# A change to a kernel

A Trainium2 kernel in Tile. Each change is traced through the code before it is run; then its result is given, and at the end why.

## The inputs

From the reference program:

~~~python
D_MODEL = 1024
BATCH = 1
SEQ = 512
DEPTH = 1
CHUNK = 64
BAND_CHUNKS = 9
ATTN_HEADS = 8
HEAD_DIM = 64
ATTN_WIDTH = ATTN_HEADS * HEAD_DIM
POOL_WINDOWS = (2, 4, 8, 16)
POOL_GROUPS = len(POOL_WINDOWS)
POOL_WIDTH = D_MODEL // 2
POOL_GROUP_DIM = POOL_WIDTH // POOL_GROUPS
MAX_REL_DIST = 256
N_REL = 2 * MAX_REL_DIST + 1
D_FF = 2816
CONV_WIDTH = 3
N_BRANCH = 2
IN_WIDTH = 3 * ATTN_WIDTH + POOL_WIDTH + N_BRANCH * D_MODEL
EPS = 1e-6
D_MIX = D_MODEL
D_PLE = 256
DA = D_MIX // 2
HA = 4
DA_V = DA // HA
DA_QK = DA_V // 2
DB = D_MIX - DA
HB = 16
DB_H = DB // HB
D_IN = 3 * DA + 3 * DB
GRID_W = 64
WIN_R = 8
WIN_C = 16
Q_COLS = 16
K_COLS = 32
ROPE_THETA = 10000.0
Q_BLOCK = 128
NEG = -1e30
N_GROUPS = 4
EXPERTS_PER_GROUP = 8
N_EXPERTS = N_GROUPS * EXPERTS_PER_GROUP
TOP_K = 2
D_EXPERT = 512
MOE_BLOCK = 128
_drawn_inputs = setup_inputs
def setup_inputs(seed=0):
    out = dict(first_inputs(seed))
    for name, value in second_inputs(seed + 1).items():
        if name != "x":
            out[name + "_2"] = value
    return out
def setup_inputs(seed=0):
    import zlib
    import numpy as np
    out = dict(_drawn_inputs(seed))
    spreads = {}
    factors = {'b_gate': 7.363,
     'rel_bias': 3.162,
     'conv_b': 3.314,
     'g_mix_2': 3.873,
     'g_qa_2': 4.955,
     'g_ka_2': 4.646,
     'lam_q1_2': 3.019,
     'g_sub_2': 5.012,
     'g_qb_2': 8.0,
     'g_kb_2': 8.0,
     'rpb_2': 5.716,
     'g_ffn_2': 3.219,
     'g_plg_2': 32.985,
     'g_ple_2': 35.725}
    for name, (base, spread) in spreads.items():
        noise = np.random.default_rng([zlib.crc32(name.encode()), seed]).standard_normal(out[name].shape)
        drawn = base * np.exp(spread * noise) if base else spread * noise
        out[name] = __import__('jax').numpy.asarray(drawn.astype(out[name].dtype))
    for name, factor in factors.items():
        out[name] = (out[name] * factor).astype(out[name].dtype)
    return out
~~~

## The kernel

This version passes the check below. Parts that the changes do not touch are left out, as marked.

~~~python
import math
from collections import deque
from contextlib import ExitStack
import numpy as np
import concourse.bacc as bacc
import concourse.bass as bass
import concourse.tile as tile
from concourse import bass_utils, mybir
F32 = mybir.dt.float32
F32R = mybir.dt.float32r
AF = mybir.ActivationFunctionType
OP = mybir.AluOpType
AX = mybir.AxisListType
PSUM = bass.MemoryType.PSUM
P = 128
S = 512
D = 1024
KC = D // P
D_FF = 2816
NF = D_FF // P
NEG = -1e30
EPS = 1e-6
LAM_INIT = 0.8 - 0.6 * math.exp(-0.3 * 0)
N_EXP = 32
SLOTS = 64
RING_A, RING_B, ONCE = 8, 4, 4
# ... lines 27 to 35 stand in the diff
def _tiles(w, order):
    k, n = w.shape
    t = w.reshape(k // P, P, n // P, P)
    ks = np.array([a for a, _ in order])
    ms = np.array([b for _, b in order])
    t = t[ks, :, ms, :]
    t = t.reshape(-1, 8, P, P).transpose(0, 2, 1, 3)
    return np.ascontiguousarray(t.reshape(-1, P, 8 * P))
def _m_major(k, ms):
    return [(kk, m) for m in ms for kk in range(k)]
def _k_major(k, ms):
    return [(kk, m) for kk in range(k) for m in ms]
_COLS = {}
def _col_layout():
    at = 0
# ... lines 51 to 59 left out
def _cst_layout():
    at = 0
    for name, n in (
        ("ident", 128), ("tri", 128), ("iota64", 64), ("invc", 64), ("b64", 8),
# ... lines 64 to 69 left out
def _constants():
    f = np.float32
    c = {}
    c["ident"] = np.eye(P, dtype=f)
# ... lines 74 to 88 left out
def _na_index():
    r, cl, kr, kc = np.meshgrid(np.arange(8), np.arange(16), np.arange(8), np.arange(32), indexing="ij")
    res = []
    for j in (0, 1, 3):
        c = 16 * j + cl
        cs = np.clip(c - 8, 0, 48)
# ... lines 95 to 102 left out
def _layout(inputs):
# ... lines 104 to 108 left out
    pT = a["p_2"][0, 0].T
    L["pT"] = np.ascontiguousarray(pT.reshape(2, P, S).transpose(1, 0, 2))
    def cols(v):
        return v.reshape(-1, P).T
# ... lines 113 to 115 left out
    parts = {
# ... lines 117 to 120 left out
        "gsub": cols(a["g_sub_2"][0]), "gqb": cols(np.tile(a["g_qb_2"][0], 4)), "gkb": cols(np.tile(a["g_kb_2"][0], 4)),
# ... lines 122 to 138 left out
    ao, po = a["w_attn_out"][0], a["w_pool_out"][0]
# ... lines 140 to 142 left out
    at = []
# ... lines 144 to 146 left out
    at = []
# ... lines 148 to 160 left out
def _r(ap):
    return ap.bitcast(F32)
# ... lines 163 to 171 left out
def _drain(gen):
    for _ in gen:
        pass
class Prog:
    def __init__(self, tc, A, ctx, stop=None):
        self.tc, self.nc, self.A, self.ctx, self.stop = tc, tc.nc, A, ctx, stop
        nc = self.nc
        self.cp = ctx.enter_context(tc.tile_pool(name="cp", bufs=1))
        self.base = ExitStack()
        self.ring = self.base.enter_context(tc.tile_pool(name="ring", bufs=4))
        self.hls = [self.base.enter_context(tc.tile_pool(name="hl", bufs=2))]
        self.nk = self.base.enter_context(tc.tile_pool(name="nk", bufs=2))
# ... lines 184 to 197 left out
        self.ident = self.cst("ident")
        self.ones = self.cp.tile([P, P], F32, name="ones")
# ... lines 200 to 207 left out
    def psum(self, mm, at):
        if self.psx is not None:
            self.psx.close()
        self.psx = ExitStack()
        self.n_mm = mm
        self.pd = self.psx.enter_context(self.tc.tile_pool(name=f"pd{mm}", bufs=mm, space=PSUM))
        self.pa = self.psx.enter_context(self.tc.tile_pool(name=f"pa{mm}", bufs=at, space=PSUM))
    def name(self, s):
        self.n += 1
        return f"{s}_{self.n}"
    def ps(self, tag="mm", shape=(P, S)):
        pool = self.pd if tag == "mm" else self.pa
        return pool.tile(list(shape), F32, tag=tag, name=self.name(tag))
    def stream(self, name, fine=0):
        ap = self.A[name]
        raws, halves = {}, {}
        def load(i):
            if i not in raws:
                raws[i] = self.ring.tile([P, 1024], F32, tag="raw", name=self.name("raw"))
                for s in (slice(0, 512), slice(512, 1024)) if i < fine else (slice(0, 1024),):
                    self.nc.sync.dma_start(raws[i][:, s], ap[i][:, s])
            return raws[i]
        def half(i, pin=False):
            if i not in halves:
                halves[i] = self.split_w(load(i), i < fine, pin)
            return halves[i]
# ... lines 234 to 240 left out
        tile_of.load = load
        tile_of.half = half
        return tile_of
    def split_w(self, raw, fine=False, pin=False):
        hl = self.hls[self.nhl // 2 % len(self.hls)]
        self.nhl += 1
        hi = hl.tile([P, 8, P], F32R, tag="wh", name=self.name("wh"))
        lo = hl.tile([P, 8, P], F32R, tag="wl", name=self.name("wl"))
        h2, l2 = hi.rearrange("p a b -> p (a b)"), lo.rearrange("p a b -> p (a b)")
        for s in (slice(0, 512), slice(512, 1024)) if fine else (slice(0, 1024),):
            i = self.nc.scalar.copy(h2[:, s], raw[:, s])
            j = self.nc.vector.tensor_sub(l2[:, s], raw[:, s], _r(h2)[:, s])
            if pin:
# ... lines 254 to 259 stand in the diff
        mm(out, w[0], x[1], start=False, stop=False)
        mm(out, w[1], x[0], start=False, stop=last)
    def dense(self, w, x, jobs, group=1, hooks=None, spare=0):
        jobs, tags = list(jobs), ["mm"] * min(group, self.n_mm) + ["at"] * (max(group - self.n_mm, 0) + spare)
        while jobs:
            now, jobs = jobs[:group], jobs[group:]
            pss = [self.ps(tags.pop(0) if tags else "mm") for _ in now]
            for h, s in enumerate(HALVES if hooks else (FULL,)):
                for k in range(now[0][1]):
                    xk = [t[:, s] for t in x(k)]
                    for (t0, n, _), ps in zip(now, pss):
                        self.mm3(ps[:, s], w(t0 + k), xk, k == 0, k == n - 1)
                        yield 650.0
# ... lines 273 to 275 left out
            for (_, _, put), ps in zip(now, pss):
                put(ps)
    def dense_halves(self, w, x, jobs, hook):
        pss = [self.ps() for _ in jobs]
# ... lines 280 to 286 left out
    def dense_tok(self, w, x, t0, put):
        pv = [self.ps() for _ in range(3)] + [self.ps("at")]
        mm = self.nc.tensor.matmul
        for k in range(KC):
            wr = w.row(t0 + 4 * k, 4)
            for b in range(4):
                xh, xl = (t[:, b * P : (b + 1) * P] for t in x(k))
                mm(pv[b], xh, wr[0], start=k == 0, stop=False)
                mm(pv[b], xl, wr[0], start=False, stop=False)
                mm(pv[b], xh, wr[1], start=False, stop=k == KC - 1)
                yield 650.0
        for b in range(4):
            put(b, pv[b])
    def dense_pairs(self, w, x, t0, put, tags, hooks=(None, None)):
        mm = self.nc.tensor.matmul
        for h in range(2):
            pv = [self.ps(t) for t in tags[h]]
            for k in range(KC):
                wr = w.row(t0 + 4 * k, 4)
                for i, ps in enumerate(pv):
                    xh, xl = (t[:, (2 * h + i) * P : (2 * h + i + 1) * P] for t in x(k))
# ... lines 308 to 314 left out
    def split(self, src, hi, lo, scale=None):
# ... lines 316 to 322 left out
    def scaled(self, at, name, c, n=1):
# ... lines 324 to 326 left out
    def ssq(self, pool=None, acc=None):
        nc, pool = self.nc, pool or self.nk
        if acc is None:
            acc = pool.tile([P, S], F32, tag="sqacc", name=self.name("sqacc"), bufs=1)
        last = {}
        def add(chunk, c, s=FULL):
# ... lines 333 to 342 left out
            ps = self.ps("at")[:, : s.stop - s.start]
# ... lines 344 to 347 left out
    def ssq_cols(self, by_token):
        nc, sums, sqs = self.nc, {}, []
        def add(chunk, c, s):
            if c == 0:
                sums[s.start] = self.ps("at")
            n = s.stop - s.start
            if c % 2 == 0:
                sqs.append(self.nk.tile([P, S], F32, tag="sq", name=self.name("sq"), bufs=3))
# ... lines 356 to 366 left out
            ps = self.ps("at")
# ... lines 368 to 374 left out
    def rstd(self, out, ps, n, pool=None, exact=False, tmp=None, unit=1.0, pin=False, behind=False):
# ... lines 376 to 382 left out
        nc.scalar.activation(out, out, AF.Exp, scale=-0.5)
# ... lines 384 to 391 left out
    def bridge(self, h, src, g, resid, xh, xl, gname, add=None, between={}):
# ... lines 393 to 420 left out
        ps = self.ps("at")
# ... lines 422 to 424 left out
    def block1(self):
        tc, nc, A = self.tc, self.nc, self.A
        self.hlx, ctx, first = ExitStack(), ExitStack(), ExitStack()
        self.hls.append(self.hlx.enter_context(tc.tile_pool(name="hl2", bufs=2, side="right")))
        mid = first.enter_context(tc.tile_pool(name="mid1", bufs=4, side="right"))
        big = ctx.enter_context(tc.tile_pool(name="big1", bufs=3))
        wk = first.enter_context(tc.tile_pool(name="wk1", bufs=2))
# ... lines 432 to 435 left out
        def A_(tag, n, name):
            return wk.tile([P, n], F32, tag=tag, name=name, bufs=2)
        w = self.stream("w_in", 1)
        xh, xl = bigt("xh"), bigt("xl")
        xc = []
        warm = self.ps("at")
# ... lines 442 to 453 left out
        add, done = self.ssq()
# ... lines 455 to 468 left out
        _drain(self.dense(w, x, [(m * 8, KC, put_qk(m)) for m in range(8)], group=3))
        _drain(self.dense_tok(w, x, 64, lambda b, ps: nc.scalar.activation(v[:, b], ps, AF.Copy, scale=r1t[:, b : b + 1])))
# ... lines 471 to 488 left out
                sc = self.ps("at")
# ... lines 490 to 502 left out
        def attention():
            both, prs = [], {0: scores(0)}
            yield 4000.0
            for h in range(8):
# ... lines 507 to 509 left out
                pr, pTs = prs.pop(h), []
                for kb in range(4):
                    pt = self.ps("at")
# ... lines 513 to 515 left out
                    pT = A_(f"p{kb}", n, f"pT{h}_{kb}")
# ... lines 517 to 520 left out
                if h % 2:
                    po = self.ps("at")
# ... lines 523 to 530 left out
        hb = wk.tile([P, 16], F32, tag="hb", name="hb", bufs=1)
# ... lines 532 to 534 left out
        def put_u(g):
            def put(ps):
                W = POOL_W[g]
                up = wk.tile([P, 16 + S], F32, tag="up", name=f"up{g}")
# ... lines 539 to 541 left out
                while sh < W:
                    nxt = wk.tile([P, 16 + S], F32, tag="win", name=f"win{g}_{sh}")
# ... lines 544 to 559 left out
        def side():
# ... lines 561 to 565 left out
        _drain(fill)
        self.log_exp_set()
        ph, pl = midt("ph", F32R), midt("pl", F32R)
# ... lines 569 to 572 left out
            ps = self.ps("at")
# ... lines 574 to 586 left out
        for m in range(KC):
            for j, (hi, lo) in enumerate(((oh, ol), (ph, pl))):
                _drain(self.dense(w, lambda k: (hi[:, k], lo[:, k]), [(m * 8 + j * 4, 4, put_y(m, j))]))
# ... lines 590 to 593 left out
        add, done = self.ssq()
# ... lines 595 to 603 left out
        _drain(self.dense(w, y, jobs[:5], group=3))
# ... lines 605 to 611 left out
        self.xhl = lambda i: (xp.tile([P, KC, S], F32R, tag="xh", name=f"xh{i}"), xp.tile([P, KC, S], F32R, tag="xl", name=f"xl{i}"))
# ... lines 613 to 615 left out
    def ffn(self):
        tc, nc, A = self.tc, self.nc, self.A
        ctx = ExitStack()
        act = ctx.enter_context(tc.tile_pool(name="act2", bufs=12))
        wk = ctx.enter_context(tc.tile_pool(name="wk2", bufs=2))
        xh, xl = self.xhl(1)
        add, done = self.ssq_cols(False)
# ... lines 623 to 662 left out
        def put_f(half, m):
            def put(ps, s=FULL):
                if half == 0:
                    nc.scalar.copy(f[:, m], ps)
# ... lines 667 to 670 left out
        for half in range(2):
            jobs = [(m * 16 + j * 8, KC, put_up(m, j)) for m in range(half * 11, half * 11 + 11) for j in range(2)]
            for n, _ in enumerate(self.dense(wu, lambda k: (xh[:, k], xl[:, k]), jobs, group=3, hooks=None if half else hooks, spare=0 if half else 2)):
# ... lines 674 to 679 left out
            if not half:
                _drain(self.dense(wd, a, jobs, group=3))
        _drain(self.dense(wd, a, jobs[:6], group=3))
        self.gp = self.scaled(8, "nffnpost", -0.5 / D, 8)
        rp = self.rp = self.nk.tile([P, S], F32, tag="r", name="rfp")
        self.dense_halves(wd, a, jobs[6:], lambda: self.rstd(rp[:, HALVES[0]], donef(HALVES[0]), D))
        self.rstd(rp[:, HALVES[1]], donef(HALVES[1]), D)
        ctx.close()
    def ple(self, T, gp):
        nc = self.nc
        t = self.mp.tile([P, 4, D], F32, name="plew", tag="hnh")
        w, pT = t[:, 0:2].rearrange("p a (b c) -> p (a b) c", c=P), t[:, 2].rearrange("p (b s) -> p b s", s=S)
        nc.sync.dma_start(pT, self.A["pT"])
        for i in range(2):
            nc.sync.dma_start(t[:, i], self.A["w_ple"][i])
        yield
        self.pn = []
        sums = self.rple = T("rple", tag="xs", bufs=1, pool=gp)
        for m in range(KC):
            if m % 4 == 0:
# ... lines 700 to 706 stand in the diff
            else:
                sq = T(f"plq{m}")
                nc.scalar.activation(sq, ps, AF.Square)
# ... lines 710 to 716 stand in the diff
        tc, nc, A = self.tc, self.nc, self.A
        left, right, work, first = ExitStack(), ExitStack(), ExitStack(), ExitStack()
        pv = left.enter_context(tc.tile_pool(name="pv3", bufs=1))
        mid = left.enter_context(tc.tile_pool(name="mid3", bufs=2))
        op = work.enter_context(tc.tile_pool(name="op3", bufs=1))
        wk = work.enter_context(tc.tile_pool(name="wk3", bufs=2))
        xh, xl = self.xhl(2)
        add, done = self.ssq_cols(True)
        w = self.stream("w_in2")
        bridge = lambda h, between={}: self.bridge(h, self.f, self.gp, self.xT, xh, xl, "gmix", None, between)
        w.half(0)
        bridge(0, {0: lambda: w.half(1, True), 2: lambda: w.half(2, True)})
        oh, ol = ({1: op.tile([P, 4, S], F32R, name=n + "1")} for n in ("oh", "ol"))
        def midt(n, dt=F32):
            return mid.tile([P, 4, S], dt, tag="mid", name=n)
        def T(n, name, dt=F32):
            return hp[0].tile([P, n], dt, tag="t", name=name, bufs=5)
        def H(tag, name, bufs=2):
            return hp[0].tile([P, S], F32, tag=tag, name=name, bufs=bufs)
        def one(name, n=1, bufs=1):
            return wk.tile([P, n], F32, tag=name.split("_")[0], name=name, bufs=bufs)
        ropeg = wk.tile([P, 384], F32, tag="rope", name="rope", bufs=1)
# ... lines 739 to 742 left out
        c2 = -0.5 / D
        gqb = self.scaled(25, "gqb", 32.0 ** -0.5 * -0.5 / 32)
        gkb = self.scaled(26, "gkb", -0.5 / 32)
        turn = {}
        for i in range(2):
            g = ropeg[:, 256 + 64 * i : 320 + 64 * i]
            t = wk.tile([P, 2, 4, 64], F32, tag=f"turn{i}", name=f"turn{i}", bufs=1)
            for o in range(2):
                for f, c in ((0, 1.0), (1, 1.0 if o else -1.0)):
                    nc.vector.scalar_tensor_tensor(
                        t[:, f, :, 32 * o : 32 * o + 32], rope[:, f], c * (-0.5 if i else 0.5 * 64.0**-0.5) / 64,
                        g[:, 32 * (o ^ f) : 32 * (o ^ f) + 32].unsqueeze(1).to_broadcast([P, 4, 32]), OP.mult, OP.mult,
                    )
            turn[i] = t
        sums, r2t, ebs = one("sums", 4), one("r2t", 4), {n: one(f"eb{n}", 4) for n in (32, 64)}
# ... lines 758 to 763 left out
        def after0():
# ... lines 765 to 767 left out
            hp.append(first.enter_context(tc.tile_pool(name="hp3", bufs=2, side="right")))
# ... lines 769 to 773 left out
        waiting = deque()
        def heads(name, n, finish, tables=None):
            k = S // n
            v = lambda t: t.rearrange("p (h d) -> p h d", d=n)
            def put(h, pss):
# ... lines 779 to 791 left out
                for i, ps in enumerate(pss):
                    y = H("hy", f"y{name}{h}{i}", 3)
                    nc.vector.tensor_mul(v(y), v(ps), q[:, i * k : (i + 1) * k].unsqueeze(2).to_broadcast([P, k, n]))
                    if tables is not None:
                        cs, sn = (tables[:, f, 2 * h + i].unsqueeze(1).to_broadcast([P, k, n]) for f in range(2))
# ... lines 797 to 801 left out
                    waiting.append((finish, 2 * h + i, y))
            return put
        def turned(finish, b, y):
            pt = self.ps("at")
# ... lines 806 to 842 left out
        _drain(project([
# ... lines 844 to 856 left out
        def n_scores(c, j):
# ... lines 858 to 868 left out
            for hp in range(2):
                s = T(512, f"s{c}{j}{hp}")
                z = one(f"zb_{c}{j}{hp}", 2, 4)
                sc = self.ps("at")
                for e in range(2):
                    hh = hp * 2 + e
                    hs = slice(32 * hh, 32 * hh + 32)
                    cs = slice(256 * e, 256 * e + 256)
# ... lines 877 to 883 left out
                for e in range(2):
                    cs = slice(256 * e, 256 * e + 256)
# ... lines 886 to 888 left out
        def n_transposes(c, j, ss):
            pT = []
            for half in range(2):
                pt = self.ps("at")
# ... lines 893 to 899 left out
        def n_values(c, j, pT):
            po = self.ps("at")
# ... lines 902 to 908 left out
            pr = po[:, :P].rearrange("p (r c) -> p r c", c=16)
# ... lines 910 to 931 left out
        _drain(fill)
# ... lines 933 to 939 left out
        def T(n, name, dt=F32):
            return dp.tile([P, n], dt, tag="t", name=name)
# ... lines 942 to 952 left out
                sc = self.ps("at")
# ... lines 954 to 964 left out
            pt = self.ps("at")
# ... lines 966 to 987 left out
            pt = self.ps("at")
# ... lines 989 to 992 left out
        def differential():
# ... lines 994 to 1001 left out
            for n in range(16):
                h, i = n // 4, n % 4
                if i == 0:
                    heads[h] = self.ps("at"), one(f"ds_{h}", 4, 2), one(f"dss_{h}", 4, 2)
# ... lines 1006 to 1011 left out
                if i == 3 and norms:
                    _drain(norms.popleft())
# ... lines 1014 to 1016 left out
            _drain(norms.popleft())
# ... lines 1018 to 1025 left out
        _drain(fill)
# ... lines 1027 to 1036 left out
        _drain(out_part(0, 4, put_x))
        left.close()
        self.base.close()
    def first_max(self, pool, out, vals, mx, n, iota, name):
# ... lines 1041 to 1044 left out
        first = pool.tile([P, 4], F32, tag="fm", name=name + "f", bufs=4)
        nc.vector.tensor_reduce(first, c, AX.X, OP.min)
        nc.vector.tensor_tensor(out, c, first.unsqueeze(2).to_broadcast([P, 4, n]), OP.is_equal)
    def open_moe(self):
        tc, nc = self.tc, self.nc
        self.moex = ExitStack()
        mp = self.mp = self.moex.enter_context(tc.tile_pool(name="mp", bufs=1, side="right"))
        self.ringa = self.moex.enter_context(tc.tile_pool(name="ringa", bufs=RING_A, side="right"))
        self.wkx = ExitStack()
        self.wk = self.wkx.enter_context(tc.tile_pool(name="wk4", bufs=1, side="right"))
        self.wrt = self.wk.tile([P, KC, 36], F32, name="wrt")
        nc.gpsimd.dma_start(self.wrt.rearrange("p a b -> p (a b)"), self.A["w_rt"])
        self.loaded, self.experts = 0, {}
        self.hnh = mp.tile([P, 4, D], F32R, name="hnh", tag="hnh")
        self.hnl = mp.tile([P, 4, D], F32R, name="hnl", tag="hnl")
        self.load_pieces(RING_A)
        self.lg = self.ps("at")
        self.sqx = self.wk.tile([P, 2, S], F32, name="sqx")
        self.late, self.lows = [], []
# ... lines 1064 to 1067 left out
        return pool.tile(shape, dt, tag="raw", name=name)
    def load_pieces(self, upto):
        while self.loaded < min(upto, 6 * N_EXP):
            i, self.loaded = self.loaded, self.loaded + 1
            e, n, h = ORDER[i]
            k = 2 if n == "w2_2" else 4
            shape, name = [P, k, 2048 // k], f"{n}_{e}_{h}"
            if i < len(FIRST):
                t = getattr(self, FIRST[i]).tile(shape, F32, tag="raw", name=name)
            else:
                t = self.piece(shape, name)
            self.nc.sync.dma_start(t, self.A[n][e].rearrange("(p h k) n -> h p k n", p=P, k=k)[h])
            self.experts.setdefault(e, {}).setdefault(n, []).append(t)
    def tokens(self, m):
        nc, wk = self.nc, self.wk
# ... lines 1083 to 1098 left out
        def rows():
            pt = self.ps("at")
# ... lines 1101 to 1111 left out
        self.late = [logits, rows]
    def route(self, st):
        tc, nc, A = self.tc, self.nc, self.A
        mp, wk = self.mp, self.wk
        posm = mp.tile([P, 4, N_EXP], F32, name="posm")
        wt = mp.tile([P, 4, N_EXP, 2], F32, name="wt")
# ... lines 1118 to 1120 left out
        def t4(name, n=0):
            return wk.tile([P, 4, n] if n else [P, 4], F32, name=name)
# ... lines 1123 to 1127 left out
        logits, rows = self.late
# ... lines 1129 to 1156 left out
            pp = self.ps("at")
# ... lines 1158 to 1165 left out
        pq = self.ps("at")
# ... lines 1167 to 1188 left out
        nc.vector.tensor_mul(q4(wt[:, :, :, 0]), bg(w8), ogb)
        pc = self.ps("at")
        for a in range(4):
            nc.tensor.matmul(pc[:, :N_EXP], one16, s16[:, a], start=a == 0, stop=a == 3)
        nc.vector.tensor_copy(cnt, pc[:, :N_EXP])
        nc.vector.tensor_reduce(cmax, pc[:, :N_EXP], AX.X, OP.max)
        yield
    def moe(self):
# ... lines 1197 to 1199 left out
        self.ringb = rb.enter_context(tc.tile_pool(name="ringb", bufs=RING_B))
        self.slots = deque([self.ringa] * RING_A + [self.ringb] * RING_B)
        gp = rb.enter_context(tc.tile_pool(name="gp5", bufs=2))
        once = ExitStack()
        self.once = once.enter_context(tc.tile_pool(name="once", bufs=ONCE))
        self.load_pieces(len(FIRST))
        routing = self.route(st)
        next(routing)
        hnh, hnl = self.hnh, self.hnl
        posm, wt, cnt, cmax = st
        HG = 4
        n = HG * SLOTS
        GS, XS = {}, {}
        def onehot(hg, each=None):
            e0 = hg * HG
            GS[hg] = []
            for b in range(4):
                if b and each is not None:
                    next(each)
                g = gp.tile([P, n], F32R, name=f"G{hg}{b}", tag="G", bufs=8)
                nc.vector.tensor_tensor(
                    g.rearrange("p (e s) -> p e s", e=HG), self.cst("iota64").unsqueeze(1).to_broadcast([P, HG, SLOTS]),
                    posm[:, b, e0 : e0 + HG].unsqueeze(2).to_broadcast([P, HG, SLOTS]), OP.is_equal,
                )
                GS[hg].append(g)
        def gather(hg):
            if hg not in GS:
                onehot(hg)
# ... lines 1228 to 1247 stand in the diff
        wk = ctx.enter_context(tc.tile_pool(name="wk5", bufs=2, side="right"))
# ... lines 1249 to 1299 stand in the diff
                nc.scalar.copy(ys, py[other])
# ... lines 1301 to 1315 stand in the diff
                ns = slice(nn * S, nn * S + S)
                self.split(y[:, ns], Yh[:, ns], Yl[:, ns])
# ... lines 1318 to 1325 stand in the diff
            cf = late[0].tile([P, N_EXP], F32, tag="cf", name="cf", bufs=1)
            need = late[0].tile([P, N_EXP, 8], mybir.dt.int32, tag="need", name="need", bufs=1)
            nc.vector.tensor_copy(cf, cnt)
            nc.vector.tensor_tensor(
                need, cf.unsqueeze(2).to_broadcast([P, N_EXP, 8]),
                self.cst("b64").unsqueeze(1).to_broadcast([P, N_EXP, 8]), OP.is_gt,
            )
            need = need.rearrange("p e b -> p (e b)")
            most = nc.values_load(cmax[0:1, 0:1], min_val=0, max_val=S)
            with tc.If(most > SLOTS):
                with tc.For_i(0, N_EXP, 1) as e:
                    with tc.For_i(1, 8, 1) as b:
                        v = nc.values_load(need[0:1, bass.ds(e * 8 + b, 1)], min_val=0, max_val=1)
                        with tc.If(v > 0):
                            spill_block(e, b)
        def spill_block(e, b):
            one = bass.ds(e, 1)
            pc = late[0].tile([P, 4], F32, tag="pc", name="pc", bufs=1)
            wc = late[0].tile([P, 4, 2], F32, tag="wc", name="wc", bufs=1)
# ... lines 1345 to 1347 left out
            nc.vector.tensor_copy(wc.unsqueeze(2), wt[:, :, one])
            g = T("Gs", n=4 * SLOTS, dt=F32R, tag="Gs", bufs=1)
            v = lambda t: t.rearrange("p (b s) -> p b s", b=4)
            nc.vector.tensor_tensor(
                v(g), self.cst("iota64").unsqueeze(1).to_broadcast([P, 4, SLOTS]),
                pc.unsqueeze(2).to_broadcast([P, 4, SLOTS]), OP.is_equal,
            )
            xs = T("xss", n=D, tag="Y", bufs=2)[:, :S]
            ps = self.ps("at")
            for f in range(KC):
                fs, cs = slice(f * P, (f + 1) * P), slice(f * SLOTS, (f + 1) * SLOTS)
                for q in range(4):
                    nc.tensor.matmul(ps[:, cs], hnh[:, q, fs], v(g)[:, q], start=q == 0, stop=False)
                    nc.tensor.matmul(ps[:, cs], hnl[:, q, fs], v(g)[:, q], start=False, stop=q == 3)
            nc.scalar.copy(xs, ps)
            po = self.ps("at")
            for q in range(4):
                nc.tensor.transpose(po[:SLOTS, q * P : (q + 1) * P], v(_r(g))[:, q], self.ident)
            OT = T("OTs", dt=F32R, tag="OT", bufs=2)
            nc.vector.tensor_copy(OT[:SLOTS], po[:SLOTS])
            ps = self.ps("at")
            for q in range(4):
                nc.tensor.matmul(ps[:SLOTS, :2], v(_r(g))[:, q], wc[:, q], start=q == 0, stop=q == 3)
            rs = T("rss", p=SLOTS, n=2, tag="rs", bufs=3)
            nc.vector.tensor_copy(rs, ps[:SLOTS, :2])
            hs = []
            for n_ in ("w1_2", "w3_2"):
                src = A[n_][one].rearrange("o (p k) n -> k p (o n)", p=P)
                ph = self.ps()
                for k in range(KC):
                    w = T(f"{n_}s{k}")
                    nc.gpsimd.dma_start(w, src[k])
                    nc.tensor.matmul(ph[:SLOTS], xs[:, k * SLOTS : (k + 1) * SLOTS], w, start=k == 0, stop=k == KC - 1)
                hs.append(ph)
            h = T("hs")
            nc.scalar.activation(h[:SLOTS], hs[0][:SLOTS], AF.Silu, scale=rs[:, 1:2])
            nc.vector.scalar_tensor_tensor(h[:SLOTS], hs[1][:SLOTS], rs[:, 0:1], h[:SLOTS], OP.mult, OP.mult)
# ... lines 1385 to 1391 stand in the diff
            src = A["w2_2"][one].rearrange("o (p k) n -> k p (o n)", p=P)
            for nn in range(2):
                ns = slice(nn * S, nn * S + S)
                py = self.ps()
                for k in range(4):
                    w = T(f"w2s{nn}{k}")
                    nc.gpsimd.dma_start(w, src[k][:, ns])
                    nc.tensor.matmul(py[:SLOTS], hT[:, k * SLOTS : (k + 1) * SLOTS], w, start=k == 0, stop=k == 3)
                self.split(py[:SLOTS], Yh[:SLOTS, ns], Yl[:SLOTS, ns])
            for f in range(KC):
                ps = self.ps("at")
                yh, yl = (y.rearrange("q (p f) -> q f p", f=KC)[:SLOTS, f] for y in (Yh, Yl))
# ... lines 1404 to 1464 stand in the diff
            nc.sync.dma_start(raws[i], A["w_plg"][2 * i : 2 * i + 2].rearrange("i p n -> p i n"))
        def half(i, pin=False):
            if i not in halves:
                t = halves[i] = self.piece([P, 2, D], f"plgs{i}", F32R)
                raw = raws[i // 2][:, i % 2]
                hi, lo = nc.scalar.copy(t[:, 0], raw), nc.vector.tensor_sub(t[:, 1], raw, _r(t[:, 0]))
                if pin:
                    self.tc.keep_in_program_order(hi)
                    self.tc.keep_in_program_order(lo)
            return halves[i]
        def w(t):
            v = half(t // 8)
            return v[:, 0, t % 8 * P : (t % 8 + 1) * P], v[:, 1, t % 8 * P : (t % 8 + 1) * P]
        raw(0)
# ... lines 1479 to 1488 stand in the diff
            sqs[c] = acc if c == 0 else T(f"tsq{c}")
            nc.scalar.activation(sqs[c], self.xT[:, c], AF.Square)
            if 1 < c:
                nc.vector.tensor_add(acc, acc, sqs[c - 1])
        for c, _ in enumerate(last[0]):
            self.split(self.xT[:, c], xh[:, c], xl[:, c], scale=self.par("gplg", c))
            if c < 2:
                half(c + 1)
            else:
                square(c - 2)
        square(KC - 2)
        square(KC - 1)
        before = sqs[KC - 1]
        raw(2)
        raw(3)
        def norm():
            ps = self.ps("at")
            nc.tensor.matmul(ps, self.ones, acc, start=True, stop=False)
            nc.tensor.matmul(ps, self.ones, before, start=False, stop=True)
            self.log_exp_set()
            self.rstd(r, ps, D, None, tmp=T("tn"))
            self.scaled(16, "gple", self.rstd(rp, self.rple, D, None, tmp=T("tp"), behind=True), 8)
        cr = -0.5 / D
        def put(m):
            def put_(ps, s=FULL):
                t = T(f"sg{m}")
                pt = pn[m // 4][:, m % 4]
                if s.start == 0:
                    nc.vector.scalar_tensor_tensor(pt, pt, self.gs[:, 16 + m : 17 + m], rp, OP.mult, OP.mult)
                nc.vector.scalar_tensor_tensor(t[:, s], ps[:, s], cr, r[:, s], OP.mult, OP.mult)
                nc.scalar.activation(t[:, s], t[:, s], AF.Sigmoid)
                nc.vector.tensor_mul(t[:, s], t[:, s], pt[:, s])
# ... lines 1521 to 1523 left out
        x = lambda k: (xh[:, k], xl[:, k])
        jobs = [(m * 8, KC, put(m)) for m in range(KC - 1)]
        for i, _ in enumerate(self.dense(w, x, jobs, group=3)):
# ... lines 1527 to 1564 left out
~~~

## The check

Each version is built for the chip and then run in the instruction-level simulator with its race detector on. The run must end, and the outputs must be finite and agree with the reference within bounds. A version can fail by a data race, a semaphore race, a deadlock, NaN or inf, wrong values, a read of memory that it has not written, or a refusal by the build. The simulator fills memory that was never written with NaN and refuses most reads of bytes that still belong to an earlier tile. Tile gives a tile its slot at its first write; tiles of one tag take their slots in the order in which the code first writes them, while other ready work may be reordered; a deadlock over slots is found when the kernel is built.

## Change 1, to the kernel above

~~~diff
--- before.py
+++ after.py
@@ -27,9 +27,9 @@
 FIRST = ["ringa"] * RING_A + ["once"] * ONCE + ["ringb"] * RING_B
 _up = lambda e: [(e, n, h) for n in ("w1_2", "w3_2") for h in range(2)]
 _down = lambda e: [(e, "w2_2", h) for h in range(2)]
-ORDER = _up(0) + _down(0) + _up(2)[:2] + _up(1) + _up(2)[2:] + _down(1)
-for _e in range(3, N_EXP + 1):
-    ORDER += (_up(_e) if _e < N_EXP else []) + _down(_e - 1)
+ORDER = _up(0) + _down(0) + _down(1) + _up(1) + _up(2) + _up(3)
+for _e in range(2, N_EXP, 2):
+    ORDER += _down(_e) + _down(_e + 1) + (_up(_e + 2) + _up(_e + 3) if _e + 2 < N_EXP else [])
 POOL_W = (2, 4, 8, 16)
 FULL = slice(0, S)
 HALVES = (slice(0, S // 2), slice(S // 2, S))
@@ -254,6 +254,10 @@
                 self.tc.keep_in_program_order(i)
                 self.tc.keep_in_program_order(j)
         return hi, lo
+    def mm(self, *args, **kw):
+        return self.tc.keep_in_program_order(self.nc.tensor.matmul(*args, **kw))
+    def tr(self, *args, **kw):
+        return self.tc.keep_in_program_order(self.nc.tensor.transpose(*args, **kw))
     def mm3(self, out, w, x, first, last):
         mm = self.nc.tensor.matmul
         mm(out, w[0], x[0], start=first, stop=False)
@@ -700,7 +704,7 @@
                 self.pn.append(self.piece([P, 4, S], f"pn{m // 4}", keep=True))
             ps = self.ps()
             for k in range(2):
-                nc.tensor.matmul(ps, w[:, 2 * m + k], pT[:, k], start=k == 0, stop=k == 1)
+                self.mm(ps, w[:, 2 * m + k], pT[:, k], start=k == 0, stop=k == 1)
             nc.scalar.copy(self.pn[m // 4][:, m % 4], ps)
             if m == 0:
                 nc.scalar.activation(sums, ps, AF.Square)
@@ -710,7 +714,7 @@
                 nc.vector.tensor_add(sums, sums, sq)
             yield
         ps = self.ps()
-        nc.tensor.matmul(ps, self.ones, sums, start=True, stop=True)
+        self.mm(ps, self.ones, sums, start=True, stop=True)
         nc.scalar.copy(sums, ps)
         yield
     def block2(self):
@@ -1228,20 +1232,21 @@
             G = GS[hg]
             xs = XS[hg] = (late[0] if hg % 2 else gp).tile([P, KC, n], F32, tag="xs", name=f"xs{hg}", bufs=1)
             for f2 in range(KC // 2):
-                ps = self.ps("at")
+                ps = self.ps()
                 for q in range(2):
                     f = 2 * f2 + q
                     for b in range(4):
                         fs = slice(f * P, (f + 1) * P)
-                        nc.tensor.matmul(ps[:, q * n : (q + 1) * n], hnh[:, b, fs], G[b], start=b == 0, stop=False)
-                        nc.tensor.matmul(ps[:, q * n : (q + 1) * n], hnl[:, b, fs], G[b], start=False, stop=b == 3)
-                nc.scalar.copy(xs[:, 2 * f2 : 2 * f2 + 2].rearrange("p a b -> p (a b)"), ps)
-                yield 1750.0
+                        self.mm(ps[:, q * n : (q + 1) * n], hnh[:, b, fs], G[b], start=b == 0, stop=False)
+                        self.mm(ps[:, q * n : (q + 1) * n], hnl[:, b, fs], G[b], start=False, stop=b == 3)
+                    if q:
+                        nc.scalar.copy(xs[:, 2 * f2 : 2 * f2 + 2].rearrange("p a b -> p (a b)"), ps)
+                    yield
         late = []
         onehot(0, routing)
         first = gather(0)
-        next(first)
-        next(first)
+        for _ in range(4):
+            next(first)
         _drain(routing)
         self.wkx.close()
         ctx = ExitStack()
@@ -1249,51 +1254,64 @@
         def T(name, p=P, n=S, dt=F32, tag="t", bufs=3, pool=None):
             pool = pool or (wk if tag in ("t", "h", "rs") else late[0])
             return pool.tile([p, n], dt, tag=tag, name=name, bufs=bufs)
-        def factors(out, g, e):
+        wt4 = T("wt4", n=4 * N_EXP * 4, dt=F32R, tag="wt4", bufs=1, pool=wk).rearrange("p (b e c l) -> p b e c l", b=4, c=2, l=2)
+        wf = wt.rearrange("p b e c -> p (b e c)")
+        wh, wl = (wt4[:, :, :, :, i].rearrange("p b e c -> p (b e c)") for i in range(2))
+        nc.vector.tensor_copy(wh, wf)
+        nc.vector.tensor_sub(wl, wf, _r(wh))
+        RS, HS, Y, OTS = {}, {}, {}, {}
+        cols = lambda pr: slice(pr % 2 * P, pr % 2 * P + P)
+        halves = lambda q: (slice(64 * q, 64 * q + 64), slice(64 - 64 * q, 128 - 64 * q))
+        def factors(pr):
+            ps = self.ps("at")
             for b in range(4):
-                nc.tensor.matmul(out, _r(g[b]), wt[:, b, e].rearrange("p e c -> p (e c)"), start=b == 0, stop=b == 3)
+                w = wt4[:, b, 2 * pr : 2 * pr + 2].rearrange("p e c l -> p (e c l)")
+                self.mm(ps[:, :8], GS[2 * pr // HG][b][:, cols(pr)], w, start=b == 0, stop=b == 3)
+            rs = RS[pr] = T(f"rs{pr}", n=2, tag="rs", bufs=3)
+            for q in range(2):
+                mine, _ = halves(q)
+                nc.vector.tensor_reduce(rs[mine], ps[mine, 4 * q : 4 * q + 4].rearrange("p (c l) -> p c l", l=2), AX.X, OP.add)
         def up(e):
             W, xs, el = self.experts[e], XS[e // HG], e % HG
-            hs = []
+            pr, q = e // 2, e % 2
+            mine, other = halves(q)
+            if q == 0:
+                HS[pr] = T(f"h{pr}", tag="h", bufs=1)
+            h = HS[pr]
             for n_ in ("w1_2", "w3_2"):
-                if hs:
-                    ps = self.ps("at")
-                    factors(ps[:SLOTS, :2], [g[:, el * SLOTS : (el + 1) * SLOTS] for g in GS[e // HG]], slice(e, e + 1))
-                    rs = T(f"rs{e}", p=SLOTS, n=2, tag="rs", bufs=3)
-                    nc.vector.tensor_copy(rs, ps[:SLOTS, :2])
                 ph = self.ps()
                 for k in range(KC):
                     rows = slice(64 * (k % 2), 64 * (k % 2) + 64)
-                    nc.tensor.matmul(
+                    self.mm(
                         ph[rows], xs[:, k, el * SLOTS : (el + 1) * SLOTS], W[n_][k // 4][:, k % 4], start=k < 2, stop=k >= KC - 2
                     )
-                t = T(f"hb{e}{n_}", p=64)
-                nc.scalar.copy(t, ph[64:128])
-                a = T(f"ha{e}{n_}", p=64, tag="t" if hs else "h", bufs=3 if hs else 2)
-                nc.vector.tensor_add(a, t, ph[0:64])
-                hs.append(a)
-            nc.scalar.activation(hs[0], hs[0], AF.Silu, scale=rs[:, 1:2])
-            nc.vector.scalar_tensor_tensor(hs[0], hs[1], rs[:, 0:1], hs[0], OP.mult, OP.mult)
-            return hs[0]
-        Y = {}
-        def down(e, h):
-            W, q = self.experts[e], e % 2
+                t = T(f"hb{e}{n_}")
+                nc.scalar.copy(t[mine], ph[other])
+                a = T(f"ha{e}{n_}") if n_ == "w3_2" else h
+                nc.vector.tensor_add(a[mine], t[mine], ph[mine])
+                if e == 0 and n_ == "w1_2":
+                    factors(0)
+            rs = RS[pr]
+            nc.scalar.activation(h[mine], h[mine], AF.Silu, scale=rs[mine, 1:2])
+            nc.vector.scalar_tensor_tensor(h[mine], a[mine], rs[mine, 0:1], h[mine], OP.mult, OP.mult)
+        def turn(pr):
+            pt, h = self.ps("at"), HS.pop(pr)
+            for k in range(4):
+                self.tr(pt[:, k * P : (k + 1) * P], h.rearrange("q (p k) -> q k p", k=4)[:, k], self.ident)
+            hT = HS[pr, "T"] = T(f"hT{pr}", tag="hT", bufs=1)
+            nc.scalar.copy(hT, pt)
+        def down(e):
+            W, pr, q = self.experts[e], e // 2, e % 2
             if q == 0:
-                Y[e // 2] = T(f"Y{e}", n=D, tag="Y", bufs=2)
-            y = Y[e // 2]
-            pt = self.ps("at")
-            for k in range(4):
-                nc.tensor.transpose(pt[:, k * SLOTS : (k + 1) * SLOTS], h.rearrange("q (p k) -> q k p", k=4)[:, k], self.ident[:64, :64])
-            hT = T(f"hT{e}", n=4 * SLOTS, tag="hT", bufs=2)
-            nc.vector.tensor_copy(hT, pt[:, : 4 * SLOTS])
-            yield
-            mine, other = slice(64 * q, 64 * q + 64), slice(64 - 64 * q, 128 - 64 * q)
+                Y[pr] = T(f"Y{pr}", n=D, tag="Y", bufs=2)
+            y, hT = Y[pr], HS[pr, "T"]
+            mine, other = halves(q)
             for nn in range(2):
                 py = self.ps()
                 for k in range(4):
                     rows = slice(64 * (k % 2), 64 * (k % 2) + 64)
-                    nc.tensor.matmul(
-                        py[rows], hT[:, k * SLOTS : (k + 1) * SLOTS], W["w2_2"][k // 2][:, k % 2, nn * S : (nn + 1) * S],
+                    self.mm(
+                        py[rows], hT[:, k * P + 64 * q : k * P + 64 * q + 64], W["w2_2"][k // 2][:, k % 2, nn * S : (nn + 1) * S],
                         start=k < 2, stop=k >= 2,
                     )
                 ys = y[mine, nn * S : (nn + 1) * S]
@@ -1301,15 +1319,13 @@
                 nc.vector.tensor_add(ys, ys, py[mine])
         def back(pr):
             g = GS[2 * pr // HG]
-            cs = slice((pr % 2) * P, (pr % 2) * P + P)
             po = self.ps("at")
             for b in range(4):
-                nc.tensor.transpose(po[:, b * P : (b + 1) * P], _r(g[b])[:, cs], self.ident)
-            OT = T(f"OT{pr}", dt=F32R, tag="OT", bufs=2)
-            nc.vector.tensor_copy(OT, po)
-            return OT
-        def combine(pr, OT):
-            y = Y.pop(pr)
+                self.tr(po[:, b * P : (b + 1) * P], _r(g[b])[:, cols(pr)], self.ident)
+            OTS[pr] = T(f"OT{pr}", dt=F32R, tag="OT", bufs=2)
+            nc.scalar.copy(OTS[pr], po)
+        def combine(pr):
+            y, OT = Y.pop(pr), OTS.pop(pr)
             Yh = T(f"Yh{pr}", n=D, dt=F32R, tag="Yh", bufs=1)
             Yl = T(f"Yl{pr}", n=D, dt=F32R, tag="Yl", bufs=1)
             for nn in range(2):
@@ -1318,8 +1334,8 @@
             yield
             for f in range(KC):
                 ps = self.ps("at")
-                nc.tensor.matmul(ps, Yh.rearrange("q (p f) -> q f p", f=KC)[:, f], OT, start=True, stop=False)
-                nc.tensor.matmul(ps, Yl.rearrange("q (p f) -> q f p", f=KC)[:, f], OT, start=False, stop=True)
+                self.mm(ps, Yh.rearrange("q (p f) -> q f p", f=KC)[:, f], OT, start=True, stop=False)
+                self.mm(ps, Yl.rearrange("q (p f) -> q f p", f=KC)[:, f], OT, start=False, stop=True)
                 nc.vector.tensor_add(self.xT[:, f], self.xT[:, f], ps)
                 yield
         def spill():
@@ -1385,7 +1401,7 @@
             pt = self.ps("at")
             for k in range(4):
                 nc.tensor.transpose(pt[:, k * SLOTS : (k + 1) * SLOTS], h[:SLOTS].rearrange("q (p k) -> q k p", k=4)[:, k], self.ident[:SLOTS, :SLOTS])
-            hT = T("hTs", n=4 * SLOTS, tag="hT", bufs=2)
+            hT = T("hTs", n=4 * SLOTS, tag="hT", bufs=1)
             nc.vector.tensor_copy(hT, pt[:, : 4 * SLOTS])
             Yh = T("Yhs", n=D, dt=F32R, tag="Yh", bufs=1)
             Yl = T("Yls", n=D, dt=F32R, tag="Yl", bufs=1)
@@ -1404,61 +1420,60 @@
                 nc.tensor.matmul(ps, yh, OT[:SLOTS], start=True, stop=False)
                 nc.tensor.matmul(ps, yl, OT[:SLOTS], start=False, stop=True)
                 nc.vector.tensor_add(self.xT[:, f], self.xT[:, f], ps)
+        def some(gen, n):
+            for _ in range(n):
+                if next(gen, "end") == "end":
+                    return
         _drain(first)
-        nxt, last = iter(()), [None]
+        self.psum(5, 3)
+        last = [None]
         tail = self.tail(last, T, gp)
-        h, pend, ots = None, None, {}
         side = self.ple(T, gp)
-        SIDE = {25: 1, 27: 2, 28: 3, 29: 3, 31: 1}
-        for e in range(N_EXP + 1):
-            if e < N_EXP:
-                self.load_pieces(6 * e + len(FIRST) - (0 if e < 2 else ONCE))
-                if e == 2:
-                    nxt = gather(1)
-                elif e and e % HG == 0 and e + HG < N_EXP:
-                    nxt = gather(e // HG + 1)
-                h2 = up(e)
-                if e == 2:
-                    self.psum(5, 3)
-                if e == 1:
-                    once.close()
-                    late.append(ctx.enter_context(tc.tile_pool(name="wk6", bufs=1)))
-                if e in (2, 24, 25):
-                    next(nxt)
-                if e != 1:
-                    next(nxt, None)
-                if e == 3:
-                    next(nxt)
-                for _ in range(SIDE.get(e, 0)):
-                    next(side)
-                if e == N_EXP - 1:
-                    next(tail)
-            if e:
-                d = down(e - 1, h)
-                next(d)
-                if pend is not None:
-                    _drain(pend)
-                    pend = None
-                if e % 2 and e > 1:
-                    ots = back((e - 1) // 2)
-                if e == N_EXP:
-                    next(tail)
-                _drain(d)
-                if e == 1:
-                    ots = back(0)
-                if (e - 1) % 2:
-                    pend = last[0] = combine((e - 1) // 2, ots)
-                    next(pend)
-            if e == HG - 1:
+        used = [0]
+        def load(n):
+            used[0] += n
+            self.load_pieces(len(FIRST) + used[0] - (2 if used[0] > 6 * N_EXP - 4 * 6 else 0))
+        up(0)
+        load(4)
+        up(1)
+        once.close()
+        late.append(ctx.enter_context(tc.tile_pool(name="wk6", bufs=1)))
+        nxt, pend = iter(()), iter(())
+        for pr in range(N_EXP // 2):
+            if pr % 2 == 0 and (pr // 2 + 1) * HG < N_EXP:
+                nxt = gather(pr // 2 + 1)
+            more = nxt if pr < N_EXP // 2 - 2 else side
+            for i in range(4):
+                some(pend, 2)
+                some(more, 0 if i % 2 and pr == N_EXP // 2 - 1 else 1)
+                if i == (1 if pr else 2):
+                    turn(pr)
+            back(pr)
+            if 2 * pr + 2 < N_EXP:
+                factors(pr + 1)
+            if pr == N_EXP // 2 - 1:
+                next(tail)
+            for e in (2 * pr, 2 * pr + 1):
+                down(e)
+                load(2)
+            pend = combine(pr)
+            next(pend)
+            if pr % 2 == 1 and (pr // 2 + 2) * HG < N_EXP:
+                onehot(pr // 2 + 2)
+            for e in (2 * pr + 2, 2 * pr + 3):
+                if e < N_EXP:
+                    up(e)
+                    load(4)
+            if pr == 1:
                 spill()
-            h = h2
+        last[0] = pend
+        some(side, 6)
+        next(tail)
         _drain(tail)
         ctx.close()
         rb.close()
     def tail(self, last, T, gp):
         nc, A = self.nc, self.A
-        xh = self.mp.tile([P, 4, D], F32R, name="txh", tag="hnh").rearrange("p a (b s) -> p (a b) s", s=S)
-        xl = self.mp.tile([P, 4, D], F32R, name="txl", tag="hnl").rearrange("p a (b s) -> p (a b) s", s=S)
         raws, halves = {}, {}
         def raw(i):
             raws[i] = self.piece([P, 2, D], f"plg{i}")
@@ -1479,10 +1494,12 @@
         raw(1)
         yield
         pn = self.pn
+        xh = self.mp.tile([P, 4, D], F32R, name="txh", tag="hnh").rearrange("p a (b s) -> p (a b) s", s=S)
+        xl = self.mp.tile([P, 4, D], F32R, name="txl", tag="hnl").rearrange("p a (b s) -> p (a b) s", s=S)
         yield
         half(0, True)
-        acc = T("tacc", tag="h", bufs=2)
-        r = T("tr", tag="h", bufs=2)
+        acc = T("tacc", tag="Y", bufs=2)
+        r = T("tr", tag="Y", bufs=2)
         rp = T("rp", tag="OT", bufs=2)
         sqs = {}
         def square(c):
~~~

### Trace

1. Hunks in order.
- `ORDER`: weight pieces now go pairwise (up/down of two experts).
- `mm`, `tr`: wrappers that pin TensorE instructions to program order.
- `ple`: its matmuls use `self.mm`.
- `gather`: PSUM tag "at" becomes "mm"; 8 yields instead of 4; four steps taken before the routing drain.
- `wt4`: [P,512] F32R in wk5, holding hi/lo parts of `wt`. `factors(pr)`: 8 columns of an "at" bank, `rs` [P,2].
- `up`: writes halves of one `h` (tag "h", bufs 1). `turn`: one `hT` per pair (bufs 1). `down`: reads `hT` columns `k*P+64*q`.
- `back`, `combine`: OT kept in `OTS`; pinned TensorE work.
- `spill_block`: `hT` bufs 2 becomes 1.
- Main loop: rewritten by pair; `spill()` at `pr == 1`.
- `tail`: `txh`/`txl` made one step later; `acc`, `r` go from tag "h" to "Y".

2. Do the pieces still meet their readers? FIRST gives ringa 0..7 = up0 (4), down0 (2), down1 (2); once = up1; ringb = up2. `load(4)` after `up(0)` asks for 16+4 = 20: pieces 16..19 = up3. At pr=0, `down(0)`, load(2) gives 20,21 = down2; `down(1)` gives 22,23 = down3; `up(2)` gives 24..27 = up4; `up(3)` gives 28..31 = up5. If twelve slots rotate as 8 ringa + 4 ringb, each new group lands on a group just consumed: up3 on up0, down2 on down0, up4 on up2. A middle trip repeats this with period 12. The body of `piece` is left out, so its exact pool rotation is not shown. The requested counts at least never run ahead of consumption. Near the end `used > 168` subtracts 2, matching the two kept `pn` pieces; the last request, 16+180-2 = 194, covers all 192.

3. Is `XS[1]` complete before `up(4)`? `gather(1)` starts at pr=0. Each pair but the last calls `some(more, 1)` four times, so pr=0 and pr=1 give 8 steps, and the eighth yield follows the last copy (`if q:`). `up(4)` comes later in pr=1. `onehot(2)` at pr=1 takes the four G slots of group 0, whose last readers `factors(1)` (pr=0) and `back(1)` (pr=1) were already issued. For the last group, `onehot(7)` runs at pr=11 and `gather(7)` in pr=12 and 13, before `up(28)` at pr=13. The order is sound.

4. Are `factors` operands right? `wt4` is 4·32·2·2 = 512 elements per partition. The slice for pair pr is (e c l) = 8 columns, contiguous. Row half q reads columns 4q..4q+3, grouped (c l), and sums l, giving c=0 and c=1 for its own expert. `wh` is written before `wl` reads it, and both before the matmul. `rs` rows 0–63 and 64–127 are both written before `rs[mine, 1:2]` is read. `factors(0)` is issued inside `up(0)`, `factors(pr+1)` before the next `up`.

5. Are the halves of `h` written before `turn`? `up(2pr)` writes rows 0–63, `up(2pr+1)` rows 64–127 through `nc.vector.tensor_add(a[mine], t[mine], ph[mine])`, whose SBUF and PSUM inputs start at the same partition. VectorE takes only one PSUM input here, as the Trainium skill's PSUM page allows. Matmul halves in `ph[rows]` sit in different quadrants, so each `start` clears only its own bits. `turn(pr)` is called after both ups, and the next `h` is written after it, so one buffer suffices. `hT` likewise: readers `down(2pr)`, `down(2pr+1)` precede the next `turn`.

6. Does `combine` finish inside one trip? After `next(pend)` it has issued the splits into `Yh{pr}`, `Yl{pr}` and stopped at its first `yield`. The eight f-steps come from `some(pend, 2)` four times in the next trip. In straight-line code Yh of pair pr+1 is first written after those readers, so `bufs=1` works there.

7. What is open when `spill()` is issued? At pr=1 the code runs `pend = combine(pr)`, `next(pend)`, then `onehot(2)`, `up(4)`, `up(5)`, and then `if pr == 1: spill()`. Nothing drains `pend` between. So `Yh1`, `Yl1` and `OT1` are written, and all sixteen matmuls reading `Yh1` and `Yl1` are issued only in pr=2, after the spill.
Question: does the spill need those slots? `spill_block` makes `Yh = T("Yhs", n=D, dt=F32R, tag="Yh", bufs=1)` and `Yl = T("Yls", ..., tag="Yl", bufs=1)` in the same pool `late[0]`, and writes them with `self.split(py[:SLOTS], Yh[:SLOTS, ns], ...)`. One slot each, held by `Yh1` and `Yl1` until their last reader.

8. Could the scheduler move pair 1's remaining matmuls ahead of the spill? The spill is a `tc.If` block, scheduled as one unit, so outside work cannot be interleaved in it. The hoist would need all eight f-steps ahead of the block. Each takes `self.ps("at")`, and the spill's own "at" tiles come earlier in the code; tiles of one tag are first written in code order, so those of the f-steps wait behind the spill's. The matmuls are also pinned by `keep_in_program_order`. Further, `nc.vector.tensor_add(self.xT[:, f], self.xT[:, f], ps)` of pair 1 is behind the spill's add to the same `xT`, and with three "at" banks eight f-steps cannot complete without those adds.
So `Yhs` waits for the release of `Yh1`, which waits for matmuls that wait for the spill block containing `Yhs`. That is a cycle.

9. Did the earlier loop have the same shape? There the spill came at e = 3. `pend = combine(0)` was begun at e = 2 and at e = 3 `_drain(pend)` ran before `spill()`; since (3-1)%2 is 0, no new combine was opened. No Yh tile had later readers, so the cycle is new.

10. Does the run-time condition avoid it? `most > SLOTS` is decided on the chip, but the block's tiles need slots when the kernel is built, so the data do not matter.

11. Remaining places. OT has two slots: `OT1` stays, `OTs` takes the slot of `OT0`, whose readers ended in pr=1. `xss` and Y: `Y1` was read by the splits already. `hTs` with one slot: `hT1` was read by `down(2)` and `down(3)`. `rs` of pair 2 was consumed by `up(4)`, `up(5)`. In the tail, `acc` and `r` take the slots of Y14 and Y15, whose splits are already issued. `side` gets 4 + 2 + 6 = 12 steps for the ten yields in `ple`; `plew` takes the slot of `hnh` only after `gather(7)`.

12. Weighing: one fault, step 8, certain on every schedule and met during the build: single-slot tags Yh and Yl are requested inside the spill while pair 1's tiles have readers placed after it. The forecast is a slot deadlock found when the kernel is built.

Verdict before the run: it deadlocks (chance of passing: 5 in 100).

### Result

The version deadlocked.

~~~text
DeadlockException: Deadlock detected!
Tile G30_10131 (needed by I-10132, InstTensorTensor from kernel.py::1224) is waiting for a slot of tag 'G' of pool 'gp5' (bufs=8); all of that tag's slots are held by G10_9131, G11_9133, G12_9135, G13_9137, G20_9445, G21_9447, G22_9449, G23_9451.
Tile Yhs_9729 (needed by I-9542, BassTileConditionalBlock from kernel.py::1351) is waiting for a slot of tag 'Yh' of pool 'wk6' (bufs=1); all of that tag's slots are held by Yh1_9439.
Tile w2_2_6_0_9899 (needed by I-9900, InstDMACopy from kernel.py::1083) is waiting for a slot of tag 'raw' of pool 'ringa' (bufs=8); all of that tag's slots are held by w1_2_7_0_9516, w1_2_7_1_9518, w2_2_4_0_9417, w2_2_4_1_9419, w2_2_5_0_9435, w2_2_5_1_9437, w3_2_7_0_9520, w3_2_7_1_9522.
Tile w1_2_8_0_9955 (needed by I-9956, InstDMACopy from kernel.py::1083) is waiting for a slot of tag 'raw' of pool 'ringb' (bufs=4); all of that tag's slots are held by w1_2_6_0_9481, w1_2_6_1_9483, w3_2_6_0_9485, w3_2_6_1_9487.
Tile plew_12291 (needed by I-12292, InstDMACopy from kernel.py::696) is waiting for a slot of tag 'hnh' of pool 'mp' (bufs=1); all of that tag's slots are held by hnh_8538.
If the tiles on a line above must be live at the same time, raise bufs= for their tag or give some of them another tag.
  line 1576, in kernel: with tile.TileContext(nc) as tc:
~~~

## Why change 1 failed

Another version passed the same check. Against the failing version:

~~~diff
--- before.py
+++ after.py
@@ -1456,6 +1456,8 @@
             for e in (2 * pr, 2 * pr + 1):
                 down(e)
                 load(2)
+            if pr == 1:
+                spill()
             pend = combine(pr)
             next(pend)
             if pr % 2 == 1 and (pr // 2 + 2) * HG < N_EXP:
@@ -1464,8 +1466,6 @@
                 if e < N_EXP:
                     up(e)
                     load(4)
-            if pr == 1:
-                spill()
         last[0] = pend
         some(side, 6)
         next(tail)
~~~

At `pr == 1` the failing loop runs `pend = combine(pr)` and `next(pend)`. That writes `Yh1` and `Yl1` and stops at the first `yield`; the eight steps that read them come from `some(pend, 2)` in the next trip. `spill()` comes before that trip. Its `spill_block` writes `Yhs` under tag "Yh", `bufs=1`, in the same pool.

The message names this pair: `Yhs_9729`, needed by the `BassTileConditionalBlock` I-9542, waits for the slot that `Yh1_9439` holds. `Yh1` is released only after the eight matmuls that read it, one in each of those steps, are done. Those steps also need "at" tiles first written after the spill's, and add to `xT` after the spill's add. The deciding rules are those the check states: a tag's tiles are first written in code order, and a slot deadlock is found at build. The lines for G30, `w2_2_6_0`, `w1_2_8_0` and `plew` are likely knock-on: work beyond the stuck block.

The first hunk moves `spill()` ahead of `combine(1)`, and the second removes the late call. By then the eight steps of `combine(0)` have been taken in trip 1, so no issued Yh tile has a reader still to come. This is a cure, as the order itself changes. The original kernel was protected by `_drain(pend)` at e = 3, with no new combine before `spill()`.

On a chip. The build stops while the instructions are being ordered, so no program exists and nothing reaches a chip.

The trace in hindsight. The forecast was right. Steps 7 and 8 decided it, and the message names the same pair, `Yhs` and `Yh1`.

Step 2 is false where it says "16+180-2 = 194". `used` ends at 4 + 16·4 + 30·4 = 188, so the last request is 16+188-2 = 202. It is still capped at 192, so the finding stands.

Step 2 rested partly on the left-out body of `piece`. Step 8 leaned partly on how the builder pins instructions, but the "at" order and the `xT` adds suffice without that. The result settles that the scheduler does not hoist the sixteen matmuls past the block. `Yl`, named beside `Yh` in step 12, does not appear in the message. No second fault was named.

To carry over. When a change moves a conditional block or splits a generator around it, list each single-slot tag that the block writes, and check that every earlier tile of that tag has its last reader issued before the block.
